# A change to a kernel

A Trainium2 kernel in raw Bass. Each change is traced through the code before it is run; then its result is given, and at the end why.

## The inputs

From the reference program:

~~~python
D_MODEL = 1024
BATCH = 1
SEQ = 256
DEPTH = 1
N_MIXERS = 4
HEAD_DIM = 64
N_Q_HEADS = D_MODEL // HEAD_DIM
N_KV_HEADS = 4
GQA_GROUP = N_Q_HEADS // N_KV_HEADS
ATTN_Q_DIM = N_Q_HEADS * HEAD_DIM
ATTN_KV_DIM = N_KV_HEADS * HEAD_DIM
ATTN_IN_DIM = ATTN_Q_DIM + 2 * ATTN_KV_DIM
SWA_WINDOW = 128
SWA_BLOCK = 128
MOBA_BLOCK = 256
MOBA_TOP_K = 3
MOBA_Q_CHUNK = 64
GLA_HEADS = 4
GLA_KEY_DIM = D_MODEL // (2 * GLA_HEADS)
GLA_VAL_DIM = D_MODEL // GLA_HEADS
GLA_GATE_RANK = 16
GLA_GATE_TEMP = 16.0
GLA_IN_DIM = 2 * GLA_HEADS * GLA_KEY_DIM + 2 * GLA_HEADS * GLA_VAL_DIM + GLA_GATE_RANK
HGRN_EXPAND = 128
HGRN_HEADS = D_MODEL // HGRN_EXPAND
HGRN_KEY_DIM = HGRN_EXPAND
HGRN_VAL_DIM = D_MODEL // HGRN_HEADS
HGRN_IN_DIM = 4 * D_MODEL
LIN_CHUNK = 64
D_FF = ((8 * D_MODEL + 3 * 256 - 1) // (3 * 256)) * 256
RMS_EPS = 1e-6
DEPTH_2 = 2
N_EVEN = (DEPTH_2 + 1) // 2
N_ODD = DEPTH_2 // 2
A_WIDTH = D_MODEL // 2
A_HEADS = 4
A_HEAD_DIM = A_WIDTH // A_HEADS
C_NOPE = 64
def setup_inputs(seed=0):
    out = dict(first_inputs(seed))
    for name, value in second_inputs(seed + 1).items():
        if name != "x":
            out[name + "_2"] = value
    return out
def setup_inputs(seed=0):
    import zlib
    import numpy as np
    out = dict(_drawn_inputs(seed))
    spreads = {}
    factors = {'norm_mix': 3.932,
     'norm_ffn': 3.049,
     'ab_norm_2': 3.131,
     'ab_head_g_2': 8.0,
     'ab_v_g_2': 6.694,
     'ab_bs_2': 6.406,
     'c_norm_2': 8.0,
     'c_q_g_2': 8.0,
     'c_kv_g_2': 8.0,
     'ffn_norm_2': 2.67,
     'final_norm_2': 2.84}
    for name, (base, spread) in spreads.items():
        noise = np.random.default_rng([zlib.crc32(name.encode()), seed]).standard_normal(out[name].shape)
        drawn = base * np.exp(spread * noise) if base else spread * noise
        out[name] = __import__('jax').numpy.asarray(drawn.astype(out[name].dtype))
    for name, factor in factors.items():
        out[name] = (out[name] * factor).astype(out[name].dtype)
    return out
~~~

## The kernel

This version passes the check below. Parts that the changes do not touch are left out, as marked.

~~~python
import math
from contextlib import ExitStack
import concourse.bass as bass
from concourse import mybir
F32 = mybir.dt.float32
F32R = mybir.dt.float32r
I32 = mybir.dt.int32
ALU = mybir.AluOpType
ACT = mybir.ActivationFunctionType
AX = mybir.AxisListType.X
P = 128
SEQ = 256
NT = SEQ // P
DM = 1024
# ... lines 15 to 28 left out
CH, CN, CR, CV = 16, 64, 32, 64
CD = CN + CR
QL, KVL = 384, 256
CIN = QL + KVL + CR
QUADS = CH // 4
PAIRS = CH // 2
SCALE = CD ** -0.5
HALF = CR // 2
# ... lines 37 to 42 left out
def weight_schedule():
# ... lines 44 to 46 left out
    at = [0]
    sched = {}
# ... lines 49 to 73 left out
    at[0] = 0
# ... lines 75 to 89 left out
    for n in (KVL + CR, KVL + CR, QL, QL):
# ... lines 91 to 93 left out
    for _ in range(QUADS):
        add("c_uq", (QL // P, 4 * CD))
# ... lines 96 to 99 left out
def build(nc, t_in, out):
    sched, n_chunks, plain_slot = weight_schedule()
    order = [c for phase in sched.values() for c in phase]
    ctx = ExitStack()
    with ctx:
# ... lines 105 to 113 left out
        x_norm = sb("x_norm", [P, NT, DM])
# ... lines 115 to 120 left out
        swap = sb("swap", [P, P])
# ... lines 122 to 147 left out
        used = [0]
        def take(parts, *shape):
            n = math.prod(shape)
            a = arena[0:parts, used[0]:used[0] + n]
            used[0] += n
            assert used[0] <= ARENA, used[0]
            if len(shape) == 1:
                return a
            names = "abcd"[:len(shape)]
            return a.rearrange(f"p ({' '.join(names)}) -> p {' '.join(names)}",
                               **{names[i]: shape[i] for i in range(len(shape))})
# ... lines 159 to 161 left out
        used[0] = 0
# ... lines 163 to 178 left out
        assert used[0] <= ARENA - P
        used[0] = 0
# ... lines 181 to 188 left out
        num_at = used[0]
# ... lines 190 to 210 left out
        used[0] = 5168
        both_gains = take(P, DM)
        used[0] = num_at
        ab_junk = take(P, NT, DM)
        used[0] = num_at
# ... lines 216 to 219 left out
        g4 = x_norm[0:AH, 0, :].rearrange("p (k t) -> p k t", k=4)
        g_am = x_norm[0:AH, 1, :].rearrange("p (k t) -> p k t", k=4)
        g_nM = x_norm[0:AH, 0, 0:2 * SEQ].rearrange("p (d t) -> p d t", d=2)
        used[0] = 0
        c_qn = take(P, CH // 2, SEQ)
        c_kn = take(P, CH // 2, SEQ)
        c_v = take(P, NT, CH * CV)
        c_qr = take(P, QUADS, SEQ)
        c_kr = take(P, SEQ)
        c_cs = take(P, 2, SEQ)
        c_p = take(P, 2, 2, NT * SEQ)
        pT_at = used[0]
        c_pT = take(P, 2, 2, 2, SEQ)
        c_gain = take(P, QL + KVL)
        c_krt = take(P, 4, NT, HALF)
        c_kr4 = take(P, NT, 4, CR)
        c_ss = take(P, NT, 2)
        c_ms = take(P, NT, 2)
        c_rs = take(P, NT, 2)
        c_var = take(P, NT)
        c_ev = take(P, NT)
        c_r = take(P, NT)
        c_nm = take(P, PAIRS, 2, NT)
# ... lines 243 to 249 stand in the diff
        c_of = x_norm[:, 0, 512:1024]
        c_rdx = x_norm[:, 1, 0:512].rearrange("p (t h e) -> p t h e", t=NT, h=4)
        psum = ctx.enter_context(nc.psum_tensor("bank", [P, 8, 512], F32))
        bank = [psum[:, i] for i in range(8)]
        S = {n: ctx.enter_context(nc.semaphore(n)) for n in (
            "hi_done lo_done mm_done acc_done head_loaded head_hi head_lo x0_loaded x1_loaded sinks_loaded small_loaded ws_loaded pos_loaded "
            "gain_loaded cgain_loaded consts_ready dist_step "
            "resid_ready ssq_ready rstd_ready xn_ready t_psum xTh_ready xTl_ready "
            "params_psum params_ready wsT_psum wsT_ready rope_angle rope_ready "
            "act_chain dve_chain pool_chain ab_uh ab_ul ab_r2_ready ab_rc_ready ab_diag_ready ab_R_psum ab_scaled "
            "warm_ready gain_rows_loaded gain_cols_psum gain_cols_ready "
            "head1_loaded head2_loaded head_t head_xh head_xl swa_rb_ready swa_R_psum swap_ready "
            "ff1_sg ff1_h ff1_t ff1_hi ff1_lo ff2_t ff2_relu ff2_h ff2_hi ff2_lo "
            "swa_q_ready swa_k_ready swa_v_ready swa_scores swa_biased swa_nmax swa_probs swa_pt_psum "
            "swa_pt_ready swa_sinks_ready swa_normed swa_o_psum swa_oh_ready swa_ol_ready "
            "g_raw_ready g4_loaded g_abs_ready g_ln_ready g_rows_ready g_cols_psum g_cols_ready g_em_ready "
            "qk_padded conv_begun conv_ready qk_ready v1_ready u_ready vb_ready sig_ready "
# ... lines 267 to 269 left out
            "c_vh c_vl c_v_psum c_v_ready c_k_psum c_k_ready c_qn_psum c_qn_ready c_raw_ready c_swap_psum c_rope_ready "
            "c_krT_psum c_krT_ready c_scores c_nmax c_probs c_pt_psum c_pt_ready c_rden_ready c_rdx_ready c_R_psum c_R_ready "
            "c_o_psum c_of_ready c_oh c_ol "
            "out_stored"
        ).split()}
        loaded = [ctx.enter_context(nc.semaphore(f"slot{s}_loaded")) for s in range(SLOTS)]
        block = ctx.enter_context(nc.Block())
        ffn_phases = ("ffn2a", "ffn2b")
        AB_OUT_ORDER = (2, 3, 0, 1)
        ab_slot = (4, 5, 6, 7, 0, 1, 2, 3)
        AB_BANK = (4, 5, 6, 7, 0, 1, 2, 3, 4, 6, 7, 6, 7)
        phase_of_norm = {1: "swa_out", 2: "ffn1", 4: "ab_out", 5: "ffn2a", 6: "c_out", 7: "ffn2b"}
        additions = {n: i for i, n in enumerate(phase_of_norm)}
        LATENTS = ((0, 1), (0, 0), (1, 1), (1, 0))
        LAT_COLS = (slice(0, QL), slice(QL, QL + KVL))
        LAT_TILES = (slice(0, 3), slice(3, 5))
        LAT_BANK = (1, 0, 3, 2)
        V_BANK = ((4, 6), (5, 4))
# ... lines 288 to 294 stand in the diff
        DEFERRED = (4, 6)
        UNSCALED = (2, 3, 4, 5, 6)
        rstd_turn = {nt: i + 1 for i, nt in enumerate(nt for nt in norm_order if nt[0] not in UNSCALED)}
        SWA_PT_BANK = ((2, 3, 2), (2, 3, 2), (2, 3, 2), (2, 0, 1))
        HALF_D = (slice(0, DM // 2), slice(DM // 2, DM))
        def half_turn(n, t, j):
            return 2 * turn[n, t] - 1 + j
        def xn_turn(n, t, j):
            return 2 * xn_order.index((n, t)) + 1 + j - 2 * NT
        def quarter(first, second, t, q):
            i = 4 * t + q
            return S[(first, second)[i % 2]], i // 2 + 1
        def quarter_bank(q):
            return bank[q][:, 0:2 * P]
        def latent_psum(i):
            t, j = LATENTS[i]
            k = LAT_TILES[j]
# ... lines 312 to 321 left out
        def raw_values(ch):
            return mixed(ch, CN + CV, slice(CN, CN + CV))
        def raw_nope(ch):
            return mixed(ch, CN + CV if ch.shape[0] == 2 else CD, slice(0, CN))
        def raw_rope(ch):
            return mixed(ch, CD, slice(CN, CD))
# ... lines 328 to 331 left out
        def rope_part(ring, ch):
            return grouped(ring, ch, CN, CR)
        def score_bank(p, e):
            return 4 + 2 * (p % 2) + e
# ... lines 336 to 338 left out
        def _(sp):
# ... lines 340 to 363 left out
            for i, ch in zip((5, 4, 0, 1, 2, 3), sched["swa_in"]):
                if ch.index == 0:
                    for q, done in enumerate((S["head_loaded"], S["head1_loaded"], S["head2_loaded"], loaded[ch.slot])):
                        k = slice(2 * q, 2 * q + 2)
# ... lines 368 to 415 left out
            for i, ch in enumerate(sched["c_in"]):
                at, half = ((QL, KVL + CR), (0, QL))[i // 2], slice(4 * (i % 2), 4 * (i % 2) + 4)
# ... lines 418 to 420 left out
            for i, ch in enumerate(sched["c_uq"]):
# ... lines 422 to 427 left out
            for t in range(NT):
                for j in range(2):
                    sp.wait_ge(S["xn_ready"], xn_turn(7, t, j))
                    sp.dma_start(o[:, t, HALF_D[j]], x_norm[:, t, HALF_D[j]]).then_inc(S["out_stored"], 16)
# ... lines 432 to 435 left out
        def _(pool):
# ... lines 437 to 516 left out
            def group_rstd(sumsq, ready, count=1, at=slice(0, 8)):
# ... lines 518 to 526 left out
            for p in range(2):
                group_rstd("h_sumsq", "h_rstd", p + 1, slice(4 * p, 4 * p + 4))
# ... lines 529 to 541 left out
            for n in range(QUADS):
# ... lines 543 to 548 left out
        def _(act):
# ... lines 550 to 556 left out
            def high(ch, it=0, stride=0):
# ... lines 558 to 560 left out
                act.activation(view(w_hi, ch), view(w_raw, ch), ACT.Copy).then_inc(S["hi_done"], 1)
            def high_half(ch, half):
                if half == 0:
                    act.wait_ge(loaded[ch.slot], 16 * (ch.use + 1))
                    act.wait_ge(S["mm_done"], ch.prev + 1)
                ins = act.activation(view(w_hi, ch)[:, half], view(w_raw, ch)[:, half], ACT.Copy)
                if half:
                    ins.then_inc(S["hi_done"], 1)
# ... lines 569 to 572 left out
            def sum_squares(n, t, js=(0, 1)):
                for j in js:
                    if n == 0:
                        act.wait_ge(S[("x0_loaded", "x1_loaded")[t]], 16)
                    elif n == 3:
# ... lines 578 to 585 left out
                    aside = (ab_junk if n == 2 else squares if n in UNSCALED else x_norm)[:, t, HALF_D[j]]
                    act.activation(aside, x_res[:, t, HALF_D[j]], ACT.Square, scale=DM ** -0.5,
                                   accum_out=ssq[:, t, j:j + 1]).then_inc(S["ssq_ready"], 1)
            def transposed_high(n, t, halves=(0, 1)):
                for half in halves:
                    act.wait_ge(S["t_psum"], 4 * n + 2 * t + half + 1)
                    act.activation(xT_hi[:, t, 4 * half:4 * half + 4, :].rearrange("p k c -> p (k c)"),
                                   bank[2 * t + half][:], ACT.Copy).then_inc(S["xTh_ready"], 1)
# ... lines 594 to 604 left out
            def scaled_high(t, q):
                act.wait_ge(*quarter("head_t", "t_psum", t, q))
                for i in range(2):
                    k = 2 * q + i
                    last = act.activation(xT_hi[:, t, k, :], quarter_bank(q)[:, i * P:(i + 1) * P], ACT.Copy,
                                          scale=gain_cols[:, k:k + 1])
                last.then_inc(quarter("head_xh", "xTh_ready", t, q)[0], 1)
            def head_high(ch, at, ready, done):
                act.wait_ge(ready, 16)
                act.activation(view(w_hi, ch)[:, at], view(w_raw, ch)[:, at], ACT.Copy).then_inc(done, 1)
# ... lines 615 to 617 left out
            for q, ready in enumerate((S["head_loaded"], S["head1_loaded"], S["head2_loaded"], loaded[0])):
                scaled_high(0, q)
                head_high(c[0], slice(2 * q, 2 * q + 2), ready, S["hi_done"] if q == 3 else S["head_hi"])
            for q in range(4):
                scaled_high(1, q)
            for half in range(2):
                head_high(c[1], slice(4 * half, 4 * half + 4), loaded[1], S["hi_done"] if half else S["head_hi"])
# ... lines 625 to 631 left out
            for t in range(NT):
                last = act.activation(swa_v[:, t], bank[5][:, t * CW:(t + 1) * CW], ACT.Copy, scale=rstd[:, t:t + 1])
# ... lines 634 to 644 left out
            def swa_transposed(g, u):
# ... lines 646 to 648 left out
                act.activation(swa_pT[:, g % 2, 4 * u:4 * u + 4, :].rearrange("p a b -> p (a b)"),
                               bank[SWA_PT_BANK[g][u]][:], ACT.Copy).then_inc(S["swa_pt_ready"], 1)
            def swa_operand(g):
                act.wait_ge(S["swa_o_psum"], g + 1)
                act.activation(xT_hi[:, :, 2 * g:2 * g + 2, :], bank[3][:].rearrange("p (k t c) -> p t k c", t=NT, k=2),
                               ACT.Copy).then_inc(S["swa_oh_ready"], 1)
# ... lines 655 to 690 left out
            def hidden_high(i, it=0, buf=0):
                act.wait_ge(S["ff1_h"], i + 1 + it)
                act.activation(ff_hi[buf][:], ff_h[:], ACT.Copy).then_inc(S["ff1_hi"], 1)
            def first_hidden_high(transposed, count, ready):
                act.wait_ge(S[transposed], count)
                act.activation(ff_hi[0][:], bank[2][:].rearrange("p (a b) -> p a b", a=2), ACT.Copy).then_inc(S[ready], 1)
# ... lines 697 to 721 left out
            def plain_high(t):
                for half in range(2):
                    act.wait_ge(S["t_psum"], 4 * 2 + 2 * t + half + 1)
                    act.activation(uT_hi[:, t, 4 * half:4 * half + 4, :].rearrange("p k c -> p (k c)"),
                                   bank[2 * t + half][:], ACT.Copy).then_inc(S["ab_uh"], 1)
            def scaled_high(t, half):
                act.wait_ge(S["ab_scaled"], 2 * t + half + 1)
                act.activation(xT_hi[:, t, 4 * half:4 * half + 4, :].rearrange("p k c -> p (k c)"),
                               bank[2 * t + half][:], ACT.Copy).then_inc(S["xTh_ready"], 1)
            def mixing_values():
                act.wait_ge(S["mm_done"], c[1].index + 1)
                for t in range(NT):
                    act.activation(ab_v1[:, t, :, 0:AD], bank[4 + t][:].rearrange("p (a b) -> p a b", a=AH),
                                   ACT.Copy, scale=ab_rc[:, t:t + 1]).then_inc(S["v1_ready"], 1)
# ... lines 736 to 740 left out
            def token_factors():
                act.wait_ge(S["ab_rc_ready"], NT)
                for t in range(NT):
                    last = act.activation(ab_diag[:, t], ident[:], ACT.Copy, scale=ab_rc[:, t:t + 1])
# ... lines 745 to 771 left out
            for i in range(4):
                ch = c[5 + i]
                act.wait_ge(S["mm_done"], ch.index + 1)
                act.activation(ab_pad[:, 2 * i:2 * i + 2, 2:2 + SEQ], pairs(5 + i), ACT.Copy).then_inc(S["qk_padded"], 1)
                for f in range(2):
                    j = 8 * (CONV // 2) + 2 * i + f
                    last = act.activation(ab_cv[:, 2 * i + f], pairs(5 + i)[:, f], ACT.Copy, scale=pcols[:, j:j + 1])
# ... lines 779 to 799 left out
            def numerators(h):
                for d in range(2):
                    act.wait_ge(S["num_psum"], 2 * h + d + 1)
                    act.activation(ab_num[:, d, h], bank[4 + d][:, 0:2 * (AD + 1)].rearrange("p (t v) -> p t v", t=NT),
                                   ACT.Copy).then_inc(S["num_ready"], 1)
            def full_high(j):
                act.wait_ge(S["ab_full"], j + 1)
                k = ab_slot[j]
                act.activation(xT_hi[:, :, k, :], ab_cv[:, j, :].rearrange("p (t c) -> p t c", t=NT),
                               ACT.Copy).then_inc(S["ab_hi"], 1)
# ... lines 810 to 881 left out
            def latent_squares(i):
# ... lines 883 to 890 left out
                act.activation(x_norm[:, t, a], bank[4 + 2 * t + 1 - j][:, 0:a.stop - a.start], ACT.Square,
                               scale=(QL, KVL)[j] ** -0.5, accum_out=c_ss[:, t, j:j + 1]).then_inc(S["c_ssq"], 1)
            def latent_high(i):
                act.wait_ge(S["c_t_psum"], i + 1)
                t, k, src = latent_psum(i)
                act.activation(xT_hi[:, t, k, :], src, ACT.Copy).then_inc(S["c_xh"], 1)
            def high_values(ch):
                act.wait_ge(loaded[ch.slot], 16 * (ch.use + 1))
                act.wait_ge(S["mm_done"], ch.prev + 1)
                act.activation(headed(value_part(w_hi, ch), CV), raw_values(ch), ACT.Copy).then_inc(S["c_vh"], 1)
            def high_keys(ch):
                act.activation(headed(nope_part(w_hi, ch), CN), raw_nope(ch), ACT.Copy).then_inc(S["hi_done"], 1)
                split[0] += 1
            def high_queries(ch):
                act.wait_ge(loaded[ch.slot], 16 * (ch.use + 1))
                act.wait_ge(S["mm_done"], ch.prev + 1)
                act.activation(headed(nope_part(w_hi, ch), CN), raw_nope(ch), ACT.Copy)
                act.activation(headed(rope_part(w_hi, ch), CR), raw_rope(ch), ACT.Copy).then_inc(S["hi_done"], 1)
                split[0] += 1
            def values(count, i, t):
                act.wait_ge(S["c_v_psum"], count)
                act.activation(c_v[:, t, i * 512:(i + 1) * 512], bank[V_BANK[i][t]][:], ACT.Copy).then_inc(S["c_v_ready"], 1)
            def query_tiles(n):
                act.wait_ge(S["c_qn_psum"], n + 1)
                act.activation(c_qn[:, 2 * n:2 * n + 2, :].rearrange("p a b -> p (a b)"), bank[QN_BANK[n]][:],
# ... lines 916 to 922 stand in the diff
            high_values(kv[0])
            latent_high(0)
            latent_high(1)
            high_values(kv[1])
            latent_squares(2)
            high_keys(kv[0])
            latent_squares(3)
            latent_high(2)
            high_keys(kv[1])
            act.wait_ge(S["c_cs_psum"], 1)
            act.activation(c_cs.rearrange("p a b -> p (a b)"), bank[1][:], ACT.Copy, scale=-SCALE).then_inc(S["c_cs_ready"], 1)
            values(1, 0, 0)
            values(2, 1, 0)
            latent_high(3)
            high_queries(q[0])
            values(3, 0, 1)
            high_queries(q[1])
            values(4, 1, 1)
            high_queries(q[2])
            query_tiles(0)
            high_queries(q[3])
            query_tiles(1)
            rope_raw(0)
            act.wait_ge(S["c_krT_psum"], 1)
            act.activation(c_kr, bank[4][:, 0:SEQ], ACT.Copy).then_inc(S["c_krT_ready"], 1)
# ... lines 948 to 954 stand in the diff
                    act.wait_ge(S["c_pt_psum"], p - 1)
                for e in range(2):
                    h = 2 * p + e
                    for t in range(NT):
                        at = slice(t * SEQ, (t + 1) * SEQ)
                        act.activation(c_p[:, p % 2, e, at], bank[score_bank(p, e)][:, at], ACT.Exp, scale=-1.0,
                                       bias=c_nm[:, p, e, t:t + 1], accum_out=c_sum[:, t, h:h + 1]).then_inc(S["c_probs"], 1)
            def denominators(n):
                act.wait_ge(S["c_R_psum"], n + 1)
                if n:
                    act.wait_ge(S["c_of_ready"], n)
                act.activation(c_R, bank[1][:], ACT.Copy).then_inc(S["c_R_ready"], 1)
# ... lines 967 to 980 stand in the diff
            output_high(QUADS - 1)
            high_upto(o[3].index + 1)
            for ch in o[:2]:
                high_upto(ch.index + 1 + SLOTS)
            c = sched["ffn2b"]
            enter_deferred(5, 6, c[2].index + 1)
            squared_relu(1, 0)
            sum_squares(7, 0)
            sum_squares(7, 1)
        @block.vector
        def _(dve):
            chain = [0]
            def step(ins):
                chain[0] += 1
                ins.then_inc(S["dve_chain"], 1)
                dve.wait_ge(S["dve_chain"], chain[0])
            dve.memset(warm, 0.0).then_inc(S["warm_ready"], 1)
# ... lines 998 to 1002 left out
            def low_half(ch, half):
                if half == 0:
                    dve.wait_ge(S["hi_done"], ch.index + 1)
                ins = dve.tensor_tensor(view(w_lo, ch)[:, half], view(w_raw, ch)[:, half],
                                        view(w_hi, ch)[:, half].bitcast(F32), ALU.subtract)
                if half:
                    ins.then_inc(S["lo_done"], 1)
# ... lines 1010 to 1019 left out
            def transposed_low(n, t, halves=(0, 1)):
                for half in halves:
                    dve.wait_ge(S["xTh_ready"], 4 * n + 2 * t + half + 1)
                    k = slice(4 * half, 4 * half + 4)
# ... lines 1024 to 1026 left out
            def add_residual(n, t, js=(0, 1)):
                for j in js:
# ... lines 1029 to 1036 left out
                    elif n - 1 in DEFERRED:
# ... lines 1038 to 1042 left out
            def enter(use, n, second, then):
                def part(half):
                    dve.wait_ge(S["hi_done"], second.index + 1)
                    k = slice(4 * half, 4 * half + 4)
# ... lines 1047 to 1050 left out
                normalise(n, 0, x_norm)
# ... lines 1052 to 1056 left out
                normalise(n, 1, x_norm)
                transposed_low(use, 1)
                low_upto(then)
            def gained(n, t, j):
# ... lines 1061 to 1063 left out
                dve.tensor_tensor(x_norm[:, t, d], x_res[:, t, d], gain[:, n % 2, d], ALU.mult).then_inc(S["xn_ready"], 1)
            def enter_deferred(use, n, then, second=None):
                def part(half):
                    if half == 0:
                        dve.wait_ge(S["hi_done"], second.index + 1)
                    k = slice(4 * half, 4 * half + 4)
# ... lines 1070 to 1126 left out
            for q in range(4):
                scaled_low(0, q)
                if q < 3:
                    head_low(c[0], slice(2 * q, 2 * q + 2), S["head_hi"], q + 1, S["head_lo"])
                else:
                    head_low(c[0], slice(6, 8), S["hi_done"], 1, S["lo_done"])
            for q in range(4):
                scaled_low(1, q)
            head_low(c[1], slice(0, 4), S["head_hi"], 4, S["head_lo"])
            head_low(c[1], slice(4, 8), S["hi_done"], 2, S["lo_done"])
            split[0] = 2
            dve.wait_ge(S["consts_ready"], 1)
            for a in range(2):
                dve.tensor_copy(swap.rearrange("p (j a i) -> p j a i", a=2, i=HALF)[:, :, a],
# ... lines 1141 to 1147 left out
            for half in range(2):
                h = slice(64 * half, 64 * half + 64)
# ... lines 1150 to 1176 left out
            def swa_maxima(g):
                hs = slice(4 * g, 4 * g + 4)
# ... lines 1179 to 1192 left out
            def swa_operand(g):
                dve.wait_ge(S["swa_oh_ready"], g + 1)
                k = slice(2 * g, 2 * g + 2)
# ... lines 1196 to 1269 left out
            def both_gained(t, j):
                d = HALF_D[j]
                dve.wait_ge(S["resid_ready"], 4 * additions[2] + 2 * t + j + 1)
                dve.tensor_tensor(x_norm[:, t, d], x_res[:, t, d], both_gains[:, d], ALU.mult).then_inc(S["xn_ready"], 1)
# ... lines 1274 to 1277 left out
            def plain_low(t, halves=(0, 1)):
                for half in halves:
                    dve.wait_ge(S["ab_uh"], 2 * t + half + 1)
                    k = slice(4 * half, 4 * half + 4)
# ... lines 1282 to 1332 left out
            def gate_rows():
# ... lines 1334 to 1336 left out
                ways = (slice(None), slice(None, None, -1))
# ... lines 1338 to 1394 left out
            def sumsq_of_outputs(p):
                hs = slice(2 * p, 2 * p + 2)
# ... lines 1397 to 1417 left out
            def normalised_outputs(p):
                hs = slice(2 * p, 2 * p + 2)
# ... lines 1420 to 1501 left out
            def latent_norm(i):
# ... lines 1503 to 1505 left out
                dve.scalar_tensor_tensor(out=x_norm[:, t, a], in0=bank[4 + 2 * t + 1 - j][:, 0:a.stop - a.start],
# ... lines 1507 to 1512 left out
            def rope_key(t):
                x1, x2 = bank[4 + 2 * t][:, KVL:KVL + HALF], bank[4 + 2 * t][:, KVL + HALF:KVL + CR]
# ... lines 1515 to 1522 left out
                dve.tensor_tensor(c_kr4[:, t, :, HALF:CR], c_krt[:, 2, t:t + 1].broadcast_to(four),
# ... lines 1524 to 1535 left out
            def low_queries(ch):
# ... lines 1537 to 1539 left out
                dve.tensor_tensor(headed(rope_part(w_lo, ch), CR), raw_rope(ch), headed(rope_part(w_hi, ch), CR).bitcast(F32),
                                  ALU.subtract).then_inc(S["lo_done"], 1)
                split[0] += 1
            def key_tiles(i, m):
# ... lines 1544 to 1548 left out
                dve.tensor_copy(c_kn[:, at:at + 2, :].rearrange("p a b -> p (a b)"),
# ... lines 1550 to 1552 left out
            def rope_cos(j):
                dve.wait_ge(S["c_raw_ready"], j + 1)
                dve.tensor_tensor(c_qr[:, 2 * j:2 * j + 2, :], bank[QR_BANK[j]][:].rearrange("p (a b) -> p a b", a=2),
                                  turned(0), ALU.mult)
            def rope_sin(j):
                dve.wait_ge(S["c_swap_psum"], j + 1)
                tmp = c_tmp.rearrange("p (a b) -> p a b", a=2)
                step(dve.tensor_tensor(tmp, bank[SWAP_BANK[j]][:].rearrange("p (a b) -> p a b", a=2), turned(1), ALU.mult))
                q = c_qr[:, 2 * j:2 * j + 2, :]
                dve.tensor_tensor(q, q, tmp, ALU.add).then_inc(S["c_rope_ready"], 1)
            q, o = sched["c_uq"], sched["c_out"]
# ... lines 1564 to 1568 left out
            latent_low(1)
            low_values(1)
            latent_norm(2)
            rope_key(1)
            low_keys(0)
            latent_low(2)
            latent_norm(3)
            low_keys(1)
            latent_low(3)
            low_queries(q[0])
            key_tiles(0, 0)
            key_tiles(0, 1)
            low_queries(q[1])
            key_tiles(1, 0)
            key_tiles(1, 1)
            low_queries(q[2])
            dve.wait_ge(S["c_cs_ready"], 1)
            low_queries(q[3])
# ... lines 1587 to 1593 stand in the diff
                dve.tensor_reduce(c_nm[:, p].rearrange("p e t -> p (e t)"), psum[:, b:b + 2].rearrange("p b (t k) -> p (b t) k", t=NT),
                                  axis=AX, op=ALU.min).then_inc(S["c_nmax"], 1)
            def reciprocals(n):
                dve.wait_ge(S["c_probs"], 8 * (n + 1))
                hs = slice(4 * n, 4 * n + 4)
# ... lines 1599 to 1604 stand in the diff
            def output(n):
                dve.wait_ge(S["c_o_psum"], 2 * n + 2)
                dve.wait_ge(S["c_R_ready"], n + 1)
                if n:
                    dve.wait_ge(S["c_ol"], n)
                dve.tensor_tensor(c_of, bank[0][:], c_R, ALU.mult).then_inc(S["c_of_ready"], 1)
            def output_low(n):
                dve.wait_ge(S["c_oh"], n + 1)
                k = slice(2 * n, 2 * n + 2)
# ... lines 1614 to 1634 stand in the diff
            c = sched["c_out"]
            low_upto(c[3].index + 1)
            low_upto(c[0].index + 1 + SLOTS)
            low_upto(c[1].index + 1 + SLOTS)
            enter_deferred(5, 6, sched["ffn2b"][2].index + 1)
            squared_relu(1, 0)
            for t in range(NT):
                add_residual(7, t)
                normalise(7, t, x_norm)
        @block.tensor
        def _(pe):
            def product(out, sh, sl, mh, ml, first, last):
                pe.matmul(out, sh, mh, start=first, stop=False)
                pe.matmul(out, sh, ml, start=False, stop=False)
                return pe.matmul(out, sl, mh, start=False, stop=last)
            def arrived(ch, it=0, stride=0):
                pe.wait_ge(S["lo_done"], ch.index + 1 + it * stride)
            def feature_major(ch, dst, between=None):
# ... lines 1653 to 1665 left out
            def token_major(ch, dst, kts=KT, k0=0, ts=(0, 1), tile0=None, low_count=None, at=()):
                hi, lo = view(w_hi, ch), view(w_lo, ch)
                for t in ts:
# ... lines 1669 to 1680 left out
            def accumulate(ch, stat_hi, stat_lo, first=False, end=False, ts=(0, 1), js=(0, 1), phase_end=False, norm=None,
                           done=(1, 1)):
                hi, lo = view(w_hi, ch), view(w_lo, ch)
                for t in ts:
                    for j in js:
                        if norm and (t, j) == ((1, 0) if norm in UNSCALED else (1, 1)):
                            transpose_tile(0, norm)
                        for k in range(2):
                            last = product(bank[4 + 2 * t + j][:], stat_hi(t, k), stat_lo(t, k),
                                           hi[:, k, 512 * j:512 * j + 512], lo[:, k, 512 * j:512 * j + 512],
                                           first and k == 0, end and k == 1)
# ... lines 1692 to 1695 left out
            def operand_out(ch, i, **more):
                arrived(ch)
                accumulate(ch, lambda t, k: xT_hi[:, t, 2 * i + k, :], lambda t, k: xT_lo[:, t, 2 * i + k, :], **more)
            def transpose_tile(t, n=None, halves=(0, 1)):
                for half in halves:
                    if n is not None:
                        pe.wait_ge(S["xn_ready"], xn_turn(n, t, half))
                    for k in range(4):
                        kk = 4 * half + k
                        last = pe.transpose(bank[2 * t + half][:, k * P:(k + 1) * P],
                                            x_norm[:, t, kk * P:(kk + 1) * P], ident[:])
# ... lines 1707 to 1738 left out
            def by_tile(ch, dst, **more):
                def visit(t, low_count=None, at=()):
                    if t == 0:
                        arrived(ch)
                    token_major(ch, dst, ts=(t,), low_count=low_count, at=at, **more)
# ... lines 1744 to 1802 left out
            def swa_scores(g, half):
# ... lines 1804 to 1810 left out
                for qs, ks, cs in ((slice(0, P), slice(0, P), slice(0, P)), (slice(P, SEQ), slice(0, SEQ), slice(P, SWA_COLS))):
                    for e in range(2):
                        at = slice(64 * e, 64 * e + 64)
# ... lines 1814 to 1850 left out
            def out_part(i, t, j, **more):
# ... lines 1852 to 1854 left out
                operand_out(o[i], i, ts=(t,), js=(j,), first=i == 0, end=i == 3, phase_end=i == 3, **more)
# ... lines 1856 to 1907 left out
            first, second = by_tile(c[0], halves(0)), by_tile(c[1], halves(1))
            first(0, low_count=4 + 1)
            second(0, at=((4, lambda: transpose_tile(1, 1, (0,))), (6, lambda: transpose_tile(1, 1, (1,)))))
            first(1, low_count=4 + 3)
            second(1)
            gate(c[2], 1, between=hidden_transposes("ff1_h", 1, "ff1_t"))
            down(c[3], 0, first=True)
# ... lines 1915 to 1925 left out
            down(c[-2], N1 - 2, ts=(0,))
            down(c[-1], N1 - 1, buf=1, ts=(0,), end=True, phase_end=True)
            down(c[-2], N1 - 2, ts=(1,))
            down(c[-1], N1 - 1, buf=1, ts=(1,), end=True, phase_end=True, norm=3)
# ... lines 1930 to 2048 left out
            operand_out(o[0], AB_OUT_ORDER[0], first=True, ts=(1,), done=None)
            pe.wait_ge(S["num_ready"], 8)
            operand_out(o[0], AB_OUT_ORDER[0], first=True, ts=(0,), done=(0, 1))
            pe.wait_ge(S["ab_lo"], 4)
            operand_out(o[1], AB_OUT_ORDER[1], ts=(0,))
            outputs_T(1)
            operand_out(o[1], AB_OUT_ORDER[1], ts=(1,))
            for t in range(NT):
                if t == 0:
                    pe.wait_ge(S["ab_lo"], 6)
                operand_out(o[2], AB_OUT_ORDER[2], ts=(t,))
                if t == 0:
                    pe.wait_ge(S["ab_lo"], 8)
                operand_out(o[3], AB_OUT_ORDER[3], ts=(t,), end=True, phase_end=True, norm=4)
# ... lines 2063 to 2070 left out
            def squared_relu(f, use, n):
# ... lines 2072 to 2074 left out
                down2(f, c[2], 0, 0, first=True)
# ... lines 2076 to 2083 left out
                for t in range(NT):
                    down2(f, c[-2], N2 - 2, 0, ts=(t,))
                    down2(f, c[-1], N2 - 1, 1, ts=(t,), end=True, phase_end=True, norm=(5, None)[f])
# ... lines 2087 to 2109 left out
            def latent_transposes(i):
                pe.wait_ge(S["c_cn_ready"], i + 1)
                t, k, dst = latent_psum(i)
                for kk in range(k.start, k.stop):
                    last = pe.transpose(dst[:, kk - k.start, :], x_norm[:, t, kk * P:(kk + 1) * P], ident[:])
# ... lines 2115 to 2131 left out
            def feature_tile(dst, hi, lo, tiles, j):
                for k in range(tiles.stop - tiles.start):
                    kk = tiles.start + k
                    last = product(dst.rearrange("p (t c) -> p t c", t=NT), hi[:, k, j * P:(j + 1) * P], lo[:, k, j * P:(j + 1) * P],
                                   xT_hi[:, :, kk, :], xT_lo[:, :, kk, :], k == 0, kk == tiles.stop - 1)
                return last
            def keys(i):
                ch = sched["c_ukv"][i]
                arrived(ch)
                hi, lo = nope_part(w_hi, ch), nope_part(w_lo, ch)
                for m in range(2):
                    for j in range(2):
                        last = feature_tile(bank[K_BANK[i][m]][:, j * SEQ:(j + 1) * SEQ], hi, lo, LAT_TILES[1], 2 * m + j)
                    last.then_inc(S["c_k_psum" if m == 0 else "mm_done"], 1)
            def queries(n):
                ch = sched["c_uq"][n]
                arrived(ch)
                hi, lo = nope_part(w_hi, ch), nope_part(w_lo, ch)
# ... lines 2150 to 2161 stand in the diff
            values(1, 0)
            pe.wait_ge(S["c_csT_ready"], 1)
            for w in range(2):
                for t in range(NT):
                    at = (2 * w + t) * P
                    last = pe.transpose(bank[1][:, at:at + P], c_csT[:, w, t].rearrange("p j a i -> p (j a i)"), ident[:])
            last.then_inc(S["c_cs_psum"], 1)
            pe.wait_ge(S["c_xl"], 3)
            values(0, 1)
            latent_transposes(3)
            pe.wait_ge(S["c_cs_ready"], 1)
            keys(0)
            pe.wait_ge(S["c_v_ready"], 1)
            values(1, 1)
            pe.wait_ge(S["c_v_ready"], 2)
            keys(1)
            pe.wait_ge(S["c_xl"], 4)
            pe.wait_ge(S["c_v_ready"], 3)
            queries(0)
            queries(1)
            pe.wait_ge(S["c_v_ready"], 4)
            for t in range(NT):
                last = pe.transpose(bank[4][:, t * P:(t + 1) * P], c_kr4[:, t].rearrange("p j e -> p (j e)"), ident[:])
            last.then_inc(S["c_krT_psum"], 1)
            pe.wait_ge(S["c_k_ready"], 2)
            queries(2)
            pe.wait_ge(S["c_k_ready"], 3)
            pe.wait_ge(S["swap_ready"], 2)
# ... lines 2190 to 2226 stand in the diff
                            at = (NT * k + t) * P
                            last = pe.transpose(bank[2 + e][:, at:at + P],
                                                c_p[:, p % 2, e, t * SEQ + k * P:t * SEQ + (k + 1) * P], ident[:])
                last.then_inc(S["c_pt_psum"], 1)
            def denominators(n):
                pe.wait_ge(S["c_rdx_ready"], n + 1)
                if n:
                    pe.wait_ge(S["c_R_ready"], n)
                for j in range(2):
                    for t in range(NT):
                        last = pe.transpose(bank[1][:, (2 * j + t) * P:(2 * j + t + 1) * P],
                                            c_rdx[:, t, 2 * j:2 * j + 2, :].rearrange("p h e -> p (h e)"), ident[:])
# ... lines 2239 to 2244 stand in the diff
                for k in range(2):
                    for e in range(2):
                        h = 2 * p + e
                        last = pe.matmul(bank[0][64 * e:64 * e + 64, j * SEQ:(j + 1) * SEQ], c_v[:, k, h * CV:(h + 1) * CV],
# ... lines 2249 to 2269 stand in the diff
            for t in range(NT):
                operand_out(o[2], 2, ts=(t,))
                operand_out(o[3], 3, ts=(t,), end=True, phase_end=True, norm=6)
            squared_relu(1, 5, 6)
INPUTS = ("x", "norm_mix", "norm_ffn", "swa_w_in", "swa_sinks", "swa_w_out", "ffn_w_gate_up", "ffn_w_down",
          "final_norm", "positions_2", "ab_norm_2", "ab_w_in_2", "ab_conv_2", "ab_gate_b_2", "ab_head_g_2",
          "ab_v_g_2", "ab_ws_2", "ab_bs_2", "ab_w_out_2", "c_norm_2", "c_w_in_2", "c_q_g_2", "c_kv_g_2",
          "c_w_uq_2", "c_w_ukv_2", "c_w_out_2", "ffn_norm_2", "ffn_w1_2", "ffn_w2_2", "final_norm_2")
def kernel(**inputs):
    import numpy as np
    import concourse.bacc as bacc
    from concourse.bass_utils import run_bass_kernel_spmd
    nc = bacc.Bacc("TRN2", target_bir_lowering=False, num_devices=1)
    arrays, t_in = {}, {}
    for name in INPUTS:
        a = np.ascontiguousarray(inputs[name])
        arrays[f"in_{name}"] = a
# ... lines 2287 to 2291 left out
~~~

## The check

Each version is built for the chip and then run in the instruction-level simulator with its race detector on. The run must end, and the outputs must be finite and agree with the reference within bounds. A version can fail by a data race, a semaphore race, a deadlock, NaN or inf, wrong values, a read of memory that it has not written, or a refusal by the build. The simulator fills memory that was never written with NaN and refuses most reads of bytes that still belong to an earlier tile.

## Change 1, to the kernel above

~~~diff
--- before.py
+++ after.py
@@ -243,7 +243,8 @@
         c_sum = take(P, NT, CH)
         c_rden = take(P, NT, CH)
         used[0] = pT_at
-        c_raw = take(P, 2, 2 * SEQ)
+        c_raw = (take(P, 2 * SEQ), x_norm[:, 1, 512:1024])
+        used[0] += 2 * SEQ
         c_tmp = take(P, 2 * SEQ)
         c_csT = take(P, 2 * NT * P).rearrange("p (w t j a i) -> p w t j a i", w=2, t=NT, j=4, a=2)
         c_R = x_norm[:, 0, 0:512]
@@ -288,7 +289,7 @@
         K_BANK = ((3, 1), (5, 0))
         QN_BANK = (6, 7, 3, 0)
         QR_BANK = (2, 1)
-        SWAP_BANK = (5, 2)
+        SWAP_BANK = (5, 0)
         norm_order = [(n, t) for n in range(8) for t in range(NT)]
         xn_order = [(n, t) for n in (0, 1, 3, 2, 4, 5, 6, 7) for t in range(NT)]
         turn = {nt: i + 1 for i, nt in enumerate(norm_order)}
@@ -916,7 +917,7 @@
                                ACT.Copy, scale=-SCALE).then_inc(S["c_qn_ready"], 1)
             def rope_raw(j):
                 act.wait_ge(S["mm_done"], sched["c_uq"][2 * j + 1].index + 1)
-                act.activation(c_raw[:, j], bank[QR_BANK[j]][:], ACT.Copy).then_inc(S["c_raw_ready"], 1)
+                act.activation(c_raw[j], bank[QR_BANK[j]][:], ACT.Copy).then_inc(S["c_raw_ready"], 1)
             kv, q, o = sched["c_ukv"], sched["c_uq"], sched["c_out"]
             latent_squares(0)
             latent_squares(1)
@@ -948,7 +949,6 @@
             high_upto(o[0].index + 1)
             query_tiles(2)
             query_tiles(3)
-            rope_raw(1)
             def probabilities(p):
                 act.wait_ge(S["c_nmax"], p + 1)
                 if p >= 2:
@@ -967,14 +967,16 @@
             def output_high(n):
                 act.wait_ge(S["c_of_ready"], n + 1)
                 act.activation(xT_hi[:, :, 2 * n:2 * n + 2, :], features(c_of), ACT.Copy).then_inc(S["c_oh"], 1)
-            for p in range(PAIRS):
-                probabilities(p)
-                if p >= 2 and p % 2 == 0:
-                    denominators(p // 2 - 1)
-                if p >= 3 and p % 2 == 1:
-                    output_high(p // 2 - 1)
-                if p in (1, 3):
-                    high_half(o[1], p // 2)
+            probabilities(0)
+            rope_raw(1)
+            probabilities(1)
+            for n in range(1, QUADS):
+                probabilities(2 * n)
+                probabilities(2 * n + 1)
+                denominators(n - 1)
+                output_high(n - 1)
+                if n < 3:
+                    high_half(o[1], n - 1)
             split[0] = o[1].index + 1
             denominators(QUADS - 1)
             high_upto(o[2].index + 1)
@@ -1587,7 +1589,6 @@
             rope_cos(0)
             rope_sin(0)
             low_upto(o[0].index + 1)
-            rope_cos(1)
             def maxima(p):
                 dve.wait_ge(S["c_scores"], p + 1)
                 b = score_bank(p, 0)
@@ -1599,6 +1600,8 @@
                 dve.reciprocal(c_rden[:, :, hs], c_sum[:, :, hs]).then_inc(S["c_rden_ready"], 1)
             def transposed_p(p):
                 dve.wait_ge(S["c_pt_psum"], p + 1)
+                if p == 1:
+                    dve.wait_ge(S["c_rope_ready"], 2)
                 if p >= 2:
                     dve.wait_ge(S["c_o_psum"], p - 1)
                 dve.tensor_copy(c_pT[:, p % 2].rearrange("p e k c -> p e (k c)"), psum[:, 2:4]).then_inc(S["c_pt_ready"], 1)
@@ -1614,21 +1617,23 @@
                 dve.tensor_tensor(xT_lo[:, :, k, :], features(c_of), xT_hi[:, :, k, :].bitcast(F32),
                                   ALU.subtract).then_inc(S["c_ol"], 1)
             maxima(0)
+            maxima(1)
+            rope_cos(1)
+            transposed_p(0)
             rope_sin(1)
-            maxima(1)
-            for p in range(PAIRS):
-                if p % 2:
-                    reciprocals(p // 2)
-                transposed_p(p)
-                if p >= 2 and p % 2 == 0:
-                    output(p // 2 - 1)
-                if p + 2 < PAIRS:
-                    maxima(p + 2)
-                if p >= 3 and p % 2 == 1:
-                    output_low(p // 2 - 1)
-                if p in (2, 4):
-                    low_half(o[1], p // 2 - 1)
+            for n in range(1, QUADS):
+                reciprocals(n - 1)
+                maxima(2 * n)
+                maxima(2 * n + 1)
+                transposed_p(2 * n - 1)
+                if n >= 2:
+                    low_half(o[1], n - 2)
+                output(n - 1)
+                transposed_p(2 * n)
+                output_low(n - 1)
             split[0] = o[1].index + 1
+            reciprocals(QUADS - 1)
+            transposed_p(PAIRS - 1)
             output(QUADS - 1)
             low_upto(o[2].index + 1)
             output_low(QUADS - 1)
@@ -2150,12 +2155,18 @@
                 for j in range(2):
                     last = feature_tile(bank[QN_BANK[n]][:, j * SEQ:(j + 1) * SEQ], hi, lo, LAT_TILES[0], j)
                 last.then_inc(S["c_qn_psum"], 1)
+                if n < QUADS - 1:
+                    query_ropes(n)
+            def query_ropes(n):
+                ch = sched["c_uq"][n]
                 last = feature_tile(bank[QR_BANK[n // 2]][:, (n % 2) * SEQ:(n % 2 + 1) * SEQ], rope_part(w_hi, ch),
                                     rope_part(w_lo, ch), LAT_TILES[0], 0)
                 last.then_inc(S["mm_done"], 1)
             def swapped(j):
                 pe.wait_ge(S["c_raw_ready"], j + 1)
-                pe.matmul(bank[SWAP_BANK[j]][:], swap[:], c_raw[:, j], start=True, stop=True).then_inc(S["c_swap_psum"], 1)
+                if j:
+                    pe.wait_ge(S["c_qn_ready"], 4)
+                pe.matmul(bank[SWAP_BANK[j]][:], swap[:], c_raw[j], start=True, stop=True).then_inc(S["c_swap_psum"], 1)
             pe.wait_ge(S["c_xl"], 2)
             values(0, 0)
             latent_transposes(2)
@@ -2190,37 +2201,34 @@
             swapped(0)
             pe.wait_ge(S["c_k_ready"], 4)
             queries(3)
+            def ropes(n):
+                if n == 0:
+                    pe.wait_ge(S["c_krT_ready"], 1)
+                    pe.wait_ge(S["c_qn_ready"], 2)
+                else:
+                    pe.wait_ge(S["c_probs"], 8 * n)
+                if n % 2 == 0:
+                    pe.wait_ge(S["c_rope_ready"], n // 2 + 1)
+                for t in range(NT):
+                    for i in range(4):
+                        at = slice(CR * i, CR * i + CR)
+                        pe.matmul(bank[4 + i][:, t * SEQ:(t + 1) * SEQ], c_qr[at, n, t * P:(t + 1) * P], c_kr[at, :],
+                                  start=t == 0, stop=False)
             def scores(p):
-                if p == 0:
-                    pe.wait_ge(S["c_krT_ready"], 1)
-                    pe.wait_ge(S["c_qn_ready"], 1)
-                if p == 1:
-                    pe.wait_ge(S["c_qn_ready"], 2)
                 if p == 4:
                     pe.wait_ge(S["c_qn_ready"], 4)
-                if p in (0, 4):
-                    pe.wait_ge(S["c_rope_ready"], p // 4 + 1)
-                if p >= 2:
-                    pe.wait_ge(S["c_probs"], 4 * (p - 1))
                 for t in range(NT):
                     for e in range(2):
                         at = slice(64 * e, 64 * e + 64)
-                        pe.matmul(bank[score_bank(p, e)][:, t * SEQ:(t + 1) * SEQ], c_qn[at, p, t * P:(t + 1) * P], c_kn[at, p, :],
-                                  start=t == 0, stop=False)
-                for t in range(NT):
-                    for e in range(2):
-                        r = 64 * (p % 2) + 32 * e
-                        at = slice(r, r + 32)
-                        last = pe.matmul(bank[score_bank(p, e)][:, t * SEQ:(t + 1) * SEQ], c_qr[at, p // 2, t * P:(t + 1) * P],
-                                         c_kr[at, :], start=False, stop=t == NT - 1)
+                        last = pe.matmul(bank[score_bank(p, e)][:, t * SEQ:(t + 1) * SEQ], c_qn[at, p, t * P:(t + 1) * P],
+                                         c_kn[at, p, :], start=False, stop=t == NT - 1)
                 last.then_inc(S["c_scores"], 1)
             def transposed_p(p):
                 pe.wait_ge(S["c_probs"], 4 * (p + 1))
                 if p:
                     pe.wait_ge(S["c_pt_ready"], p)
                 else:
-                    pe.wait_ge(S["c_rope_ready"], 2)
-                    pe.wait_ge(S["c_qn_ready"], 4)
+                    pe.wait_ge(S["c_qn_ready"], 3)
                 for e in range(2):
                     for k in range(2):
                         for t in range(NT):
@@ -2239,6 +2247,8 @@
                 last.then_inc(S["c_R_psum"], 1)
             def outputs(p):
                 pe.wait_ge(S["c_pt_ready"], p + 1)
+                if p == 0:
+                    pe.wait_ge(S["c_rope_ready"], 2)
                 if p >= 2 and p % 2 == 0:
                     pe.wait_ge(S["c_of_ready"], p // 2)
                 j = p % 2
@@ -2249,21 +2259,28 @@
                                          c_pT[:, p % 2, e, k, :], start=k == 0, stop=k == 1)
                 last.then_inc(S["c_o_psum"], 1)
             o = sched["c_out"]
+            ropes(0)
             scores(0)
+            scores(1)
+            query_ropes(QUADS - 1)
+            transposed_p(0)
             swapped(1)
-            scores(1)
-            for p in range(PAIRS):
-                transposed_p(p)
-                if p + 2 < PAIRS:
-                    scores(p + 2)
-                elif p == PAIRS - 2:
-                    pe.wait_ge(S["c_ol"], 1)
-                    operand_out(o[0], 0, first=True, ts=(0,))
-                else:
-                    operand_out(o[0], 0, first=True, ts=(1,))
-                if p % 2:
-                    denominators(p // 2)
-                outputs(p)
+            for n in range(1, QUADS):
+                ropes(n)
+                scores(2 * n)
+                scores(2 * n + 1)
+                transposed_p(2 * n - 1)
+                outputs(2 * n - 2)
+                outputs(2 * n - 1)
+                denominators(n - 1)
+                transposed_p(2 * n)
+            transposed_p(PAIRS - 1)
+            denominators(QUADS - 1)
+            outputs(PAIRS - 2)
+            outputs(PAIRS - 1)
+            pe.wait_ge(S["c_ol"], 1)
+            for t in range(NT):
+                operand_out(o[0], 0, first=True, ts=(t,))
             for t in range(NT):
                 operand_out(o[1], 1, ts=(t,))
             pe.wait_ge(S["c_ol"], 4)
~~~

### Trace

**Step 1. Hunks in diff order.**
- `c_raw` becomes a pair: 512 arena columns at `pT_at`, and `x_norm[:, 1, 512:1024]`. `used[0] += 2 * SEQ` keeps a gap.
- `SWAP_BANK[1]` goes from bank 2 to bank 0.
- `rope_raw` indexes `c_raw[j]`.
- ACT: `rope_raw(1)` moves between `probabilities(0)` and `probabilities(1)`. The pair loop becomes a loop over n = 1..3 with `denominators`, `output_high` and `high_half(o[1], n - 1)`.
- DVE: `rope_cos(1)` moves after `maxima(1)`. `transposed_p(1)` gains a `c_rope_ready` wait. The loop becomes n = 1..3 with `low_half(o[1], n - 2)` before `output(n - 1)`.
- PE: `query_ropes` splits out of `queries`. `swapped(1)` waits `c_qn_ready` 4. New `ropes(n)` opens banks 4..7. `scores` loses its waits and its rope part. `transposed_p(0)` and `outputs(0)` change waits. The main loop is regrouped, and `operand_out(o[0], ...)` moves to the end.

**Step 2. Arena and `x_norm` space.** `c_pT` is 2·2·2·256 = 2048 columns. First half of `c_raw` 512, gap 512, `c_tmp` 512 and `c_csT` 512 also make 2048, so `c_pT[:, 0]` covers `c_raw[0]` plus the gap, and `c_pT[:, 1]` covers `c_tmp` and `c_csT`. Does `transposed_p(0)` destroy a live operand? `swapped(0)` reads `c_raw[0]`, and DVE has already waited `c_swap_psum` 1 in `rope_sin(0)`. `c_tmp` is safe until `transposed_p(1)`, which waits `c_rope_ready` 2.

The second half of `c_raw` meets the normalised latents at columns 512..639 of token tile 1. Their reader is `latent_transposes`, earlier on PE than `query_ropes(3)`, whose `mm_done` gates `rope_raw(1)`. `c_of` is tile 0 and `c_rdx` is columns 0..511, so neither overlaps.

**Step 3. `ropes(n)` in PSUM.** For n = 0 the banks are 4..7. Bank 4 was last read for `c_krT_ready`; bank 5 by `rope_sin(0)`, hence `c_rope_ready` 1; banks 6 and 7 by `query_tiles(0)` and `(1)`, hence `c_qn_ready` 2. All are waited. For n = 1 the wait is `c_probs` 8, the eight exponentials of pairs 0 and 1; for n = 3 it is 24.

Bank 4+i and rows 32i agree with `score_bank(p, e)`, since i = 2(p%2)+e. `start=t == 0` clears the bank's bits once. The t = 1 rope overwrites clear columns, and the later `start=False` scores add, as the Trainium skill's PSUM page describes for `has_written`.

Do different row tiles meet in one bank? In bank 5 the rope uses rows 32..63 and the score rows 64..127. The rope matmuls use 32 rows and the score matmuls 64, so the two are not row tiles of one tiling mode, the case for which the PSUM page gives a collision. The same holds in bank 6, where the rope uses rows 64..95 and the score rows 0..63.

**Step 4. Banks 0 to 3.** `transposed_p(0)` writes banks 2 and 3. Bank 2 is free by `c_rope_ready` 1 in `ropes(0)`, and bank 3 by `c_qn_ready` 3. Bank 0: `swapped(1)` waits `c_qn_ready` 4, then `outputs(0)` waits `c_rope_ready` 2. Bank 1: `rope_cos(1)` waits `c_raw_ready` 2, so both readers follow `query_ropes(3)`. `denominators(0)` is issued after `outputs(0)`, whose rope wait covers `rope_cos(1)`. No conflict is visible.

**Step 5. Opening order.** Could the delayed `query_ropes(3)` block? It needs `scores(1)`, which needs only `query_tiles(0)`, `query_tiles(1)` and `rope_sin(0)`; all stand before ACT's `high_upto(o[0].index + 1)` and DVE's `low_upto(o[0].index + 1)`. `probabilities(0)` needs `maxima(0)`. `rope_raw(1)` then releases `rope_cos(1)` and `swapped(1)`. The opening runs.

**Step 6. First trip, n = 1.** PE: `ropes(1)` at `c_probs` 8, scores 2 and 3, `transposed_p(1)`, outputs 0 and 1, denominators 0, `transposed_p(2)`. DVE: reciprocals 0, maxima 2 and 3, `transposed_p(1)`, no `low_half`, `output(0)`, `transposed_p(2)`, `output_low(0)`. ACT: probabilities 2 and 3, denominators 0, `output_high(0)`, `high_half(o[1], 0)`. `output(0)` needs `c_o_psum` 2 and `c_R_ready` 1; both arrive. `high_half` with half 0 increments nothing: the code has `if half: ins.then_inc(S["hi_done"], 1)`.

**Step 7. Middle trip, n = 2.** PE passes `ropes(2)` at `c_probs` 16, scores 4 and 5, `transposed_p(3)`, and outputs 2 (`c_of_ready` 1). DVE does `reciprocals(1)`, maxima 4 and 5, and `transposed_p(3)`, so `c_pt_ready` reaches 4. `outputs(3)` and `denominators(1)` on PE can follow.

DVE then meets `low_half(o[1], 0)`. Its first line is `if half == 0: dve.wait_ge(S["hi_done"], ch.index + 1)`, so it needs `hi_done` at `o[1].index + 1`. Who supplies that? ACT's `high_upto(o[0].index + 1)` completes only the chunks up to `o[0]`. The `o[1]` increment comes from `high_half(o[1], 1)`, which ACT issues at n = 2 after probabilities 4 and 5, `denominators(1)` and `output_high(1)`.

`output_high(1)` begins `act.wait_ge(S["c_of_ready"], n + 1)`, so it needs 2. The second `c_of_ready` increment is DVE's `output(1)`, which stands after `low_half(o[1], 0)` in the same trip. DVE waits for ACT's second half, and ACT waits for DVE's `output(1)`.

**Step 8. Is there an escape?** Could `hi_done` already be at the value? `split[0] = o[1].index + 1` is set on ACT only after the loop, and the following `high_upto(o[2].index + 1)` starts from there, so `o[1]`'s count is left to `high_half`. Could another instruction raise `c_of_ready`? The printed `output` is its source, called once per n.

The removed order avoided this: `high_half(o[1], 1)` came at p = 3 after `output_high(0)`, while DVE issued `output(0)` before `low_half(o[1], 0)` at p = 2. There `c_of_ready` 1 sufficed. The new order asks for 2.

**Step 9. Remaining places.** PE reaches `transposed_p(4)` and sticks at `ropes(3)`, whose `c_probs` 24 is met by pairs 4 and 5, and whose scores can run. It then stops at `transposed_p(5)` for `c_pt_ready` 5, which DVE's `transposed_p(4)` after `output(1)` would supply. No engine can break the cycle.

**Step 10. Weighing.** The banks, the overlay and the opening all close. The cycle at n = 2 is independent of timing: DVE holds at `hi_done` for `o[1]`, and ACT holds at `c_of_ready` 2. No earlier fault was found, so the forecast is that the run never ends.

Verdict before the run: it deadlocks (chance of passing: 3 in 100).

### Result

The version deadlocked.

~~~text
DeadlockException: Deadlock detected!
simulate(): machine quiescent with 24 timeline(s) still parked — deadlock:
  core 0 I-1231: parked on SemWait { wait: SyncWait { sync_type: semaphore, id: 247, ant_name: Some("c_of_ready"), wait_mode: sem_ge_imm, wait_value: Some(2), wait_reg: None }, receive_overhead_ns: 8 }
  core 0 I-2218: parked on SemWait { wait: SyncWait { sync_type: semaphore, id: 100, ant_name: Some("hi_done"), wait_mode: sem_ge_imm, wait_value: Some(104), wait_reg: None }, receive_overhead_ns: 7 }
  core 0 I-260: parked on SemWait { wait: SyncWait { sync_type: semaphore, id: 101, ant_name: Some("lo_done"), wait_mode: sem_ge_imm, wait_value: Some(104), wait_reg: None }, receive_overhead_ns: 0 }
  core 0 I-520: parked on SemWait { wait: SyncWait { sync_type: semaphore, id: 242, ant_name: Some("c_rden_ready"), wait_mode: sem_ge_imm, wait_value: Some(3), wait_reg: None }, receive_overhead_ns: 8 }
  core 0 I-5354: parked on SemWait { wait: SyncWait { sync_type: semaphore, id: 241, ant_name: Some("c_pt_ready"), wait_mode: sem_ge_imm, wait_value: Some(5), wait_reg: None }, receive_overhead_ns: 29 }
[cut]
~~~

## Trying a fix

Step 7 found this cycle. `hi_done` at 104 is the Vector engine's wait in `low_half(o[1], 0)`; `c_of_ready` at 2 is `output_high(1)` on the Scalar engine. `c_pt_ready` at 5 is the Tensor engine held behind them, as step 9 says. The message is cut.

~~~diff
--- before.py
+++ after.py
@@ -1627,9 +1627,9 @@
                 maxima(2 * n + 1)
                 transposed_p(2 * n - 1)
-                if n >= 2:
-                    low_half(o[1], n - 2)
                 output(n - 1)
                 transposed_p(2 * n)
                 output_low(n - 1)
+                if n >= 2:
+                    low_half(o[1], n - 2)
             split[0] = o[1].index + 1
             reciprocals(QUADS - 1)
~~~

At n = 2 `output(1)` now raises `c_of_ready` to 2 before `low_half` waits, so `output_high(1)` and `high_half(o[1], 1)` can run. Both low halves still precede `split[0]` and `low_upto(o[2].index + 1)`, keeping the `lo_done` order. Recounting the n = 3 trip and the tail shows every wait supplied. The remaining risk is a race in the new bank or overlay sharing that the deadlock hid, or one resting on left-out lines. Chance of passing: 85 in 100.

The patched version passed the check.

The run confirms that the cycle is gone and that no second fault lay behind it in this check; the patched version was not run on a chip. The patch cures the fault: `output(1)` now precedes the wait for `hi_done`. It gives up only the place of `low_half` ahead of `output(n - 1)`, in trip 3 too, where half 1 waits for nothing. Tying 104 to `o[1]` rests on the left-out schedule. The recount of trip 3 and the tail also rests on left-out lines, such as those that raise `c_rdx_ready`.

## Why change 1 failed

The rule comes from the code: each engine meets its waits in program order, so no engine may wait for an increment that another engine can issue only after it has received one from a later instruction of the first. The Trainium skill's debugging page names unsatisfiable semaphore waits as a cause of hangs, so a chip would hang too (not run).

The trace in hindsight. The forecast was right. Step 7 decided it, and step 8 showed why the earlier order escaped.

Step 5 is false where `scores(1)` "needs only `query_tiles(0)`, `query_tiles(1)` and `rope_sin(0)`": `ropes(0)`, ahead of it on PE, also waits `c_krT_ready` 1. ACT issues that increment before `high_upto(o[0].index + 1)`, so the conclusion holds.

Step 9 is false where PE "sticks at `ropes(3)`": its 24 is met, and PE stops at `transposed_p(5)`, as the same step goes on to say.

Step 1 is false where "`scores` loses its waits": the diff keeps `if p == 4:` with its `c_qn_ready` 4 wait. That wait is met before the loop, because `swapped(1)` waits for the same value, so the forecast does not change.

The failing run agrees that the opening and trip 1 run. The patched version keeps the `c_raw` overlay, the `ropes` banks and the bank 0 to 3 reuse, and the checker accepts them. Nothing there is shown for a chip.

To carry over. When loops on several engines are regrouped, list for each trip what each engine waits for, which instruction supplies it, and which waits the supplying engine must pass first. Check above all a split operation such as `high_half`/`low_half`, whose single increment comes with its last half.
